# A change to a kernel

A Trainium2 kernel in raw Bass. Each change is traced through the code before it is run; then its result is given, and at the end why.

## The inputs

From the reference program:

~~~python
D_MODEL = 1024
BATCH = 1
SEQ = 512
DEPTH = 2
DEC_BATCH = 8
DEC_SEQ = 1
PAST_LEN = 2048
PAGE_SIZE = 128
N_MIXERS = 2
N_NSA_LAYERS = (DEPTH + 1) // 2
N_GLA_LAYERS = DEPTH // 2
NSA_HEADS = 16
NSA_HEAD_DIM = D_MODEL // NSA_HEADS
NSA_KV_HEADS = 4
NSA_GROUP = NSA_HEADS // NSA_KV_HEADS
NSA_Q_COLS = NSA_HEADS * NSA_HEAD_DIM
NSA_KV_COLS = 2 * NSA_KV_HEADS * NSA_HEAD_DIM
NSA_GATE_OFF = NSA_Q_COLS + 3 * NSA_KV_COLS
NSA_PROJ = NSA_GATE_OFF + 3 * NSA_HEADS
CMP_BLK = 64
SEL_BLK = 64
N_SEL = 16
WINDOW = 512
WIN_Q_BLK = 128
SEL_Q_BLK = 32
ATTN_SCALE = NSA_HEAD_DIM ** -0.5
ROPE_THETA = 10000.0
NEG_INF = -1e30
SEL_FORCE = 1e4
GLA_HEADS = 4
GLA_DK = D_MODEL // 2
GLA_DV = D_MODEL
GLA_DK_HEAD = GLA_DK // GLA_HEADS
GLA_DV_HEAD = GLA_DV // GLA_HEADS
GLA_RANK = 16
GLA_TAU = 16.0
GLA_CHUNK = 32
GLA_SCALE = GLA_DK_HEAD ** -0.5
GLA_PROJ = 2 * GLA_DK + 2 * GLA_DV + GLA_RANK
D_FF = -(-8 * D_MODEL // (3 * 256)) * 256
DN_ALPHA = (2.0 * DEPTH) ** 0.25
~~~

The reference program's inputs, by name, type and shape:

~~~text
x_prompt: float32 [1, 512, 1024]
x_sample: float32 [8, 1, 1024]
cache_cmp_kv: float32 [1, 160, 128, 2, 4, 64]
cache_slc_kv: float32 [1, 160, 128, 2, 4, 64]
cache_win_kv: float32 [1, 8, 512, 2, 4, 64]
state_gla: float32 [1, 8, 4, 128, 256]
page_table: int32 [8, 16]
nsa_w_in: float32 [1, 1024, 2608]
nsa_b_gate: float32 [1, 48]
nsa_pe_cmp: float32 [1, 64, 2, 64]
nsa_w_cmp1: float32 [1, 64, 2, 64, 64]
nsa_w_cmp2: float32 [1, 2, 64, 64]
nsa_w_out: float32 [1, 1024, 1024]
gla_w_in: float32 [1, 1024, 3088]
gla_w_gate2: float32 [1, 16, 512]
gla_b_gate2: float32 [1, 512]
gla_norm_g: float32 [1, 1024]
gla_w_out: float32 [1, 1024, 1024]
ffn_w_gu: float32 [2, 1024, 5632]
ffn_w_down: float32 [2, 2816, 1024]
ln_g: float32 [2, 2, 1024]
ln_b: float32 [2, 2, 1024]
~~~

## The kernel

This version passes the check below. Parts that the changes do not touch are left out, as marked.

~~~python
from collections import namedtuple
from contextlib import ExitStack
import numpy as np
import concourse.bass as bass
from concourse import mybir
ALU = mybir.AluOpType
ACT = mybir.ActivationFunctionType
AX = mybir.AxisListType
F32 = mybir.dt.float32
F32R = mybir.dt.float32r
I32 = mybir.dt.int32
BF16 = mybir.dt.bfloat16
U32 = mybir.dt.uint32
P = 128
# ... lines 15 to 24 left out
PAGES = PAST // PAGE
N_POOL = 160
HEADS = 16
G = 4
R = 4
D = 64
# ... lines 31 to 34 left out
SCALE = D ** -0.5
# ... lines 36 to 54 left out
        self.eng, self.sem, self.n = eng, sem, 0
# ... lines 56 to 59 left out
class Semaphores:
    def __init__(self, nc):
        self.nc, self.all = nc, []
    def new(self, name):
        self.all.append(self.nc.alloc_semaphore(name))
# ... lines 65 to 69 left out
def split_heads(x, a):
    return 8 * (x // R) + 4 * a + x % R
def phase_project(nc, io, ps, xT, X, S, cst):
# ... lines 73 to 78 left out
    Wq = W[:, :, 0:HEADS * D].rearrange("p k (j a r d) -> p k j a r d", j=2, a=2, r=R)
# ... lines 80 to 83 left out
    with ExitStack() as ctx:
        def sb(name, shape, dt=F32):
            return ctx.enter_context(nc.sbuf_tensor(name, shape, dt))
        def sem(name):
            return cst["sems"].new(name)
# ... lines 89 to 93 left out
        by_sin, by_cos = (nc.alloc_sbuf_tensor_at("by_" + n, [P, 2, NTOK], F32, offset=S["rows_at"] + (16 + 8 * i) * NTOK)
                          for i, n in enumerate(("sin", "cos")))
# ... lines 96 to 124 left out
        def arrived(u):
            return sum(32 if v < QT else 16 for v in range(u % RAWS, u + 1, RAWS))
# ... lines 127 to 132 left out
        def take_natural(copy, br, t, done):
            n = br * NT + t
            for a, dst in enumerate(natural(br)):
# ... lines 136 to 143 left out
        def _(sp):
# ... lines 145 to 147 left out
            for u in range(NU):
# ... lines 149 to 157 left out
                if u == SPREAD0 - 1:
                    sp.wait_ge(pt_in, 16)
                    for hf in range(2):
                        sp.dma_start(S["rows0"][64 * hf:64 * hf + 64, 32], io["nsa_pe_cmp"][0, :, 0, :].unsqueeze(1)
                                     .to_broadcast([BLK, G, D])).then_inc(cst["rows0_in"], 16)
# ... lines 163 to 170 left out
            for br in range(3):
# ... lines 172 to 175 left out
                for a, src in enumerate(natural(br)):
# ... lines 177 to 318 left out
        def _(dve):
# ... lines 320 to 352 left out
            for a in range(2):
                own = slice(64 * a, 64 * a + 64)
                q = S["qT"][own, :, SEQ:NTOK].rearrange("p (j r) b -> p j r b", j=2)
# ... lines 356 to 359 left out
                for j in range(2):
                    h0 = 8 * j + 4 * a
                    nc.vector.tensor_copy(S["qz"][own, j, :, h0:h0 + 4].rearrange("p b r -> p r b"),
                                          S["qrT"][own, 4 * j:4 * j + 4, SEQ:NTOK])
            for br in range(2):
                nc.vector.tensor_copy(S["knew"][:, br], S["kT"][:, br, :, SEQ:NTOK])
def phase_compress(nc, io, ps, S, cst):
    QP = 32
    SHARE = (0, 13, 23, QP)
    PARTS = NB * PAGES // QP
# ... lines 370 to 373 left out
    UN = [(c, p) for c in range(2) for p in range(PARTS)]
# ... lines 375 to 381 left out
    with ExitStack() as ctx:
        def sb(name, shape, dt=F32):
            return ctx.enter_context(nc.sbuf_tensor(name, shape, dt))
        def sem(name):
            return cst["sems"].new(name)
        rows = (S["rows0"], sb("rows", [P, QP + EXTRA, G, D]))
        w1 = S["w1"]
        w2 = sb("w2", [P, D])
# ... lines 390 to 393 left out
        other, pre, sig = (nc.alloc_sbuf_tensor_at("c_" + n, [P, 2, MAXC], F32,
                                                   offset=cst["raw_at"] + 8 * NALL + 8 * MAXC * i)
                           for i, n in enumerate(("other", "pre", "sig")))
# ... lines 397 to 412 left out
        def load_part(eng, n, by, arrived):
            c, p = UN[n]
# ... lines 415 to 423 left out
        def rows_there(pe, n):
# ... lines 425 to 427 left out
            for by, arrived in enumerate((rows_sp, rows_act, rows_sw)):
                pe.wait_ge(arrived[n % 2], 16 * (SHARE[by + 1] - SHARE[by]) * (n // 2 + n % 2))
        @block.sync
        def _(sp):
# ... lines 432 to 435 left out
            for n in range(1, len(UN)):
# ... lines 437 to 439 left out
        def _(pool):
            for n, (c, p) in enumerate(UN):
                if n:
                    load_part(pool, n, 2, rows_sw)
                if n and p == 0:
                    for hf in range(2):
                        pool.dma_start(rows[n % 2][64 * hf:64 * hf + 64, QP], io["nsa_pe_cmp"][0, :, c, :].unsqueeze(1)
                                       .to_broadcast([BLK, G, D])).then_inc(ex_in, 16)
        @block.scalar
        def _(act):
# ... lines 450 to 452 left out
            for n, (c, p) in enumerate(UN):
                own = slice(64 * c, 64 * c + 64)
                k = COLS + extra(n)
                if n == len(UN) - 1:
# ... lines 457 to 465 left out
                nc.scalar.activation(sig[own, :, 0:k], pre[own, :, 0:k], ACT.Sigmoid).then_inc(sig_done, 1)
                if n + 2 < len(UN):
                    load_part(act, n + 2, 1, rows_act)
        @block.vector
        def _(dve):
# ... lines 471 to 508 left out
            for n, (c, p) in enumerate(UN):
                if n == len(UN) - 1:
# ... lines 511 to 513 left out
                own, far = slice(64 * c, 64 * c + 64), slice(64 - 64 * c, 128 - 64 * c)
# ... lines 515 to 524 left out
                if p == 0:
                    nc.vector.tensor_copy(other[own, 0, COLS:COLS + 1], bank[far, 0, COLS:COLS + 1]).then_inc(bias_done, 1)
                    dve.wait_ge(bias_done, 2 * c + 1)
                    nc.vector.tensor_tensor(pe_bias[own], bank[own, 0, COLS:COLS + 1], other[own, 0, COLS:COLS + 1],
                                            ALU.add).then_inc(bias_done, 1)
                nc.vector.tensor_copy(other[own, :, 0:k], bank[far, :, 0:k]).then_inc(other_done, 1)
# ... lines 531 to 534 left out
                nc.vector.scalar_tensor_tensor(out=pre[own, :, 0:k], in0=bank[own, :, 0:k], scalar=pe_bias[own],
                                               in1=other[own, :, 0:k], op0=ALU.add, op1=ALU.add).then_inc(pre_done, 1)
                dve.wait_ge(sig_done, n + 1)
                dve.wait_ge(pre_done, n + 1)
                if n in EX:
                    nc.vector.tensor_tensor(hid[own, :, NALL - XC:NALL], pre[own, :, COLS:k], sig[own, :, COLS:k], ALU.mult)
                nc.vector.tensor_tensor(hid[own, :, p * COLS:(p + 1) * COLS], pre[own, :, 0:COLS],
                                        sig[own, :, 0:COLS], ALU.mult).then_inc(hid_done, 1)
# ... lines 543 to 546 left out
        def _(pe):
# ... lines 548 to 577 left out
            for n, (c, p) in enumerate(UN):
                m = slots(n)
                if n == len(UN) - 1:
# ... lines 581 to 591 left out
                for d in range(D // 2):
                    if n == len(UN) - 1 and d % 8 == 4 and d < 28:
                        (prompt_values, prompt_scores, turn_scores)[d // 8]()
                    for far in range(2):
                        for hf in range(2):
                            half = slice(64 * hf, 64 * hf + 64)
                            ins = nc.tensor.matmul(ps[64 * far:64 * far + 64, 2 * (n % 2) + hf, 0:m * G],
                                                   w1[half, c, d + D // 2 * far, :], flat[half, d + D // 2 * far, :],
                                                   start=(d == 0), stop=(d == D // 2 - 1), tile_position=(64 * hf, 64 * far))
                ins.then_inc(conv_done, 1)
            pe.wait_ge(hid_done, len(UN))
# ... lines 603 to 609 left out
def load_pages(eng, io, S, i, step, batches, arrived, free=None):
    kind, q, s = step
# ... lines 612 to 615 left out
        at = [(q * QB + b) * PAGES + s * SUBP + m for b in batches for m in range(SUBP)]
# ... lines 617 to 621 left out
    for n, b in enumerate(batches):
# ... lines 623 to 630 left out
def diagonal_v(eng, S, heads, arrived):
    npb = SEQ // BLK
    for h in heads:
        for u in range(2):
            eng.dma_start(S["vb"][h * npb + u:(h + 1) * npb:2, h, :],
                          S["vp"][h // R:TILES * G:G, u * D:(u + 1) * D]).then_inc(arrived, 16)
def phase_cmp_attention(nc, io, ps, S, cst):
    NPB = SEQ // BLK
    COLS = NB * PAGES * G
    with ExitStack() as ctx:
        def sb(name, shape, dt=F32):
            return ctx.enter_context(nc.sbuf_tensor(name, shape, dt))
        def sem(name):
            return cst["sems"].new(name)
        vp, sp_, vb, pT = S["vp"], S["p_cmp"], S["vb"], S["pT"]
# ... lines 646 to 668 left out
        def _(pool):
            nc.gpsimd.memset(psT[:], 0.0).then_inc(psT_zero, 1)
            nc.gpsimd.memset(vb[:], 0.0).then_inc(vb_zero, 1)
# ... lines 672 to 676 left out
        def _(pe):
# ... lines 678 to 702 left out
            for q in range(2):
                for n in range(8):
                    hf, c = n // 4, n % 4
                    ins = nc.tensor.matmul(ps[:, 4, q * D:(q + 1) * D], psT[:, n, 4 * q:4 * q + 4, :],
# ... lines 707 to 715 left out
        def _(act):
            act.wait_ge(pT_done, 1)
            nc.scalar.copy(pT[:], ps[:, 3, :].rearrange("p (t q) -> p t q", t=TILES))
# ... lines 719 to 727 left out
            nc.scalar.copy(S["ocmp"][:], ps[:, 4, 0:2 * D].rearrange("p (q d) -> p q d", q=2))
# ... lines 729 to 760 left out
def phase_attention(nc, io, ps, X, S, cst, next_units):
    assert SEQ // BLK <= N_SEL and SEQ <= WIN
    UN = [(p, t, br) for p in range(HEADS // 2) for t in (3, 0, 2, 1) for br in range(2)]
    U = len(UN)
# ... lines 765 to 776 left out
    TLAG, VLAG, EB = 4, 5, 4
    def width(n):
        return (UN[n][1] + 1) * P
    def blocks(n):
        k = UN[n][1] + 1
# ... lines 782 to 784 left out
    for n in range(U + VLAG + 1):
        prompt.append(("qk", n, 0, 2.2 * width(n) / 1000 if n < U else 0.0))
        if TLAG <= n < U + TLAG:
            for f, part in enumerate(blocks(n - TLAG)):
                prompt.append(("turn", n - TLAG, f, 0.11 * len(part)))
        if VLAG <= n < U + VLAG:
            prompt.append(("pv", n - VLAG, 0, 1.15 * width(n - VLAG) / 1000))
    sample = []
    for i in range(NK + 1):
        for f in range(4):
            if i < NK:
                sample.append(("keys", i, f, 0.225))
            if f == 1 and i:
                sample.append(("scores", i - 1, 0, 0.0))
    sample += [("probs", 0, f, 0.2) for f in range(FILLS)]
    for i in range(NK, 2 * NK):
        sample.append(("values", i, 0, 1.4))
        if i < NK + FILLS:
            sample.append(("probs", 1, i - NK, 0.0))
        if i in (NK + SUBS - 1, 2 * NK - 1):
            sample.append(("outs", (i - NK) // SUBS, 0, 0.0))
        if i in (NK + SUBS, 2 * NK - 1):
            sample.append(("back", (i - NK) // SUBS - (i == NK + SUBS), 0, 0.0))
    ORDER = []
    whole_p, whole_s = sum(x[3] for x in prompt), 1.04 * sum(x[3] for x in sample)
    took_p = took_s = 0.0
    at_s = 0
    for step in prompt:
        ORDER.append(step[:3])
        took_p += step[3]
        while at_s < len(sample) and took_s / whole_s <= took_p / whole_p:
            ORDER.append(sample[at_s][:3])
# ... lines 817 to 823 stand in the diff
            return f == 0 and UN[n][1] != 1
        if kind == "back":
            return False
        return f != 3 if kind == "keys" else f % 2 == 0
    with ExitStack() as ctx:
        def sb(name, shape, dt=F32):
            return ctx.enter_context(nc.sbuf_tensor(name, shape, dt))
        def sem(name):
            return cst["sems"].new(name)
        e_ring, e_last = sb("e4", [P, EB - 1, 2, 512]), nc.alloc_sbuf_tensor_at("e4_last", [P, 2, 512], F32, offset=S["ckT_at"])
        e = [e_ring[:, i] for i in range(EB - 1)] + [e_last[:]]
        pT = sb("pT4", [P, 2, 8, P])
        o_raw = sb("o_raw", [P, 2, P])
        causal = S["causal"]
        pnmx, psm, rg = (sb(n, [P, 4, 2]) for n in ("nmx4", "sm4", "rg4"))
        above, unit = sb("above_diagonal", [P, P], BF16), sb("unit_diagonal", [P, P], BF16)
        above_ready = sem("above_ready")
# ... lines 841 to 847 stand in the diff
               for q, at in enumerate(("qT_at", "naturals_at"))]
        sc = sb("sc", [P, QUADS, KEYS])
        gm, hot, hotT = S["gmask"], S["hot"], S["hotT"]
        own_gates = nc.alloc_sbuf_tensor_at("own_gates", [P, QUADS, 3, HEADS], F32, offset=S["qT_at"] + 1536)
        hm, gq, gs = S["hmask"], sb("gate_q", [P, QUADS, 3]), sb("gate_s", [P, QUADS, 2])
        nmx, sm = sb("nmx3", [P, QUADS, 2]), sb("sm3", [P, QUADS, 2])
        at = S["qT_at"] + NPG * P * 4
        og = nc.alloc_sbuf_tensor_at("og", [P, 2, G, D], F32, offset=at)
        red = nc.alloc_sbuf_tensor_at("red", [P, 2, D], F32, offset=at + 2048)
        acc = nc.alloc_sbuf_tensor_at("acc", [P, QUADS, 2, D], F32, offset=at + 2560)
        pnT = nc.alloc_sbuf_tensor_at("pnT", [NB, QUADS, 2, P], F32, offset=at + 3584)
        pn = nc.alloc_sbuf_tensor_at("pn", [P, QUADS, 2, NB], F32, offset=at + 5632)
        in_sp, in_sw = cst["pages_sp"], cst["pages_sw"]
        sc_done, sc_out, mx_ready, exp_done, pn_done = (
            sem(n) for n in ("sc_done", "sc_out", "mx_ready3", "exp_done3", "pn_done"))
        pv_done, og_done, acc_ready, vch = (sem(n) for n in ("pv_done3", "og_done3", "acc_ready", "p3_vchain"))
# ... lines 864 to 879 stand in the diff
                    eng.wait_ge(fill_done, FILL["keys", i - DEPTH, 3] + 1)
                else:
                    eng.wait_ge(pv_done, i - DEPTH - NK + 1)
            load_pages(eng, io, S, i, STEPS[i], batches, arrived, free)
        @block.sync
        def _(sp):
            diagonal_v(sp, S, range(VB_SP), cst["vb_in_sp"])
            for i in range(DEPTH, len(STEPS)):
                load(sp, i, range(SP_B), in_sp)
            sp.wait_ge(sc_done, NK)
            for u in range(RAW):
                load_unit(sp, cst["raw"], cst["w_in"]["t0"], u, next_units[u])
        @block.gpsimd
        def _(pool):
            def scale(n):
                w = width(n)
                pool.wait_ge(rg_ready, n + 1)
                part = e[n % EB][:, :, 0:w]
                nc.gpsimd.tensor_tensor(part, part, rg[:, n % 4].unsqueeze(2).to_broadcast([P, 2, w]), ALU.mult)\
                    .then_inc(scaled, 1)
            for kind, n, f in ORDER:
                if kind == "qk" and 2 <= n < U + 2:
                    scale(n - 2)
                if (kind == "keys" and f == 1 or kind == "values") and n >= 1 and n + DEPTH - 1 < len(STEPS):
                    load(pool, n + DEPTH - 1, range(SP_B, QB), in_sw)
        @block.tensor
# ... lines 906 to 913 stand in the diff
                if n >= 2:
                    pe.wait_ge(pexp_done, 2 * (n - 1))
                for lo, hi in ((0, t * P), (t * P, width(n))):
                    for a in range(2):
                        if hi > lo:
                            nc.tensor.matmul(ps[:, SCORE[n % 2] + a, lo:hi], S["qrT"][own(a), p, t * P:(t + 1) * P],
                                             S["kT"][own(a), br, p // R, lo:hi], start=True, stop=lo < t * P,
                                             tile_position=(64 * a, 0))
                for a in range(2):
                    ins = nc.tensor.matmul(ps[:, SCORE[n % 2] + a, t * P:width(n)], unit[:], above[:], start=False, stop=True)
                ins.then_inc(qk_done, 1)
            def turn(n, f):
                pe.wait_ge(scaled, n + 1)
                b = fill(("turn", n, f))
                for x, (a, k) in enumerate(blocks(n)[f]):
                    ins = nc.tensor.transpose(ps[:, b, x * P:(x + 1) * P], e[n % EB][:, a, k * P:(k + 1) * P],
                                              cst["ident"][:])
                ins.then_inc(fill_done, 1)
            def pv(n):
# ... lines 933 to 938 stand in the diff
                    else:
# ... lines 940 to 952 stand in the diff
                pe.wait_ge(in_sp[i % DEPTH], 16 * SP_B * SUBP * (i // DEPTH + 1))
                pe.wait_ge(in_sw[i % DEPTH], 16 * (QB - SP_B) * SUBP * (i // DEPTH + 1))
            def keys(i, f):
                if f == 0:
                    here(i)
                j, hb = f // 2, f % 2
                at = fill(("keys", i, f))
                for b in range(2):
                    for m in range(SUBP):
                        ins = nc.tensor.transpose(ps[:, at, (2 * b + m) * P:(2 * b + m + 1) * P],
                                                  ring[:, i % DEPTH, 2 * hb + b, m, j * P:(j + 1) * P], cst["ident"][:])
                ins.then_inc(fill_done, 1)
            def scores(i):
                _, q, s = STEPS[i]
                for f in range(4):
                    taken(pe, ("keys", i, f))
                if i >= 1:
                    pe.wait_ge(sc_out, i)
                else:
# ... lines 972 to 977 stand in the diff
                                               kTs[:, i % 2, j, b, :], start=(j == 0), stop=(j == 1),
                                               tile_position=(0, 32 * b))
                if s == SUBS - 1:
                    for br in range(2):
                        for j in range(2):
                            for b in range(QB):
                                row = q * QB + b
                                ins = nc.tensor.matmul(ps[32 * b:32 * b + 32, SAMPLE, KW + br:KW + br + 1],
                                                       S["qz"][:, j, row, :], S["knew"][:, br, j, row:row + 1],
                                                       start=(j == 0), stop=(j == 1), tile_position=(0, 32 * b))
                ins.then_inc(sc_done, 1)
            def probs(q, f):
                pe.wait_ge(exp_done, 2 * (q + 1))
                at = fill(("probs", q, f))
                if f < FILLS - 1:
                    for u in range(4):
                        k = key0(4 * f + u)
                        ins = nc.tensor.transpose(ps[:, at, u * P:(u + 1) * P], sc[:, q, k:k + P], cst["ident"][:])
                else:
                    pe.wait_ge(pn_done, 2 * (q + 1))
                    for br in range(2):
                        ins = nc.tensor.transpose(ps[0:NB, at, br * P:(br + 1) * P], pn[:, q, br, :], cst["ident"][:])
                ins.then_inc(fill_done, 1)
            def values(i):
# ... lines 1002 to 1011 left out
                if s in (0, SUB_S):
                    v = (S["slcv"], S["winv"])[br][0:NB, TILES, :]
                    nc.tensor.matmul(ps[:, SAMPLE, out], pnT[:, q, br, :], v, start=True, stop=False)
                for m in range(SUBP):
                    page = s * SUBP + m
                    for b in range(QB):
                        ins = nc.tensor.matmul(ps[32 * b:32 * b + 32, SAMPLE, out], pTs[q][:, page, 32 * b:32 * b + 32],
# ... lines 1019 to 1022 left out
            def back(q):
                pe.wait_ge(acc_ready, 2 * (q + 1))
                nc.tensor.transpose(ps[:, fill(("back", q, 0)), 0:P], acc[:, q].rearrange("p u d -> p (u d)"),
                                    cst["ident"][:]).then_inc(fill_done, 1)
            pe.wait_ge(cst["att_tab"], 16 * 5)
            for q in range(QUADS):
                ins = nc.tensor.matmul(ps[:, SAMPLE, q * 48:(q + 1) * 48], hotT[:, q, :], S["gates"][0:NB, TILES, :],
# ... lines 1030 to 1032 left out
            for kind, n, f in ORDER:
                if kind == "qk":
                    if n < U:
                        qk(n)
                elif kind == "turn":
                    turn(n, f)
                elif kind == "pv":
                    pv(n)
                elif kind == "keys":
                    keys(n, f)
                elif kind == "scores":
                    scores(n)
                elif kind == "probs":
                    probs(n, f)
                elif kind == "values":
                    values(n)
                elif kind == "back":
                    back(n)
        def take(eng, copy, step):
            kind, n, f = step
            eng.wait_ge(fill_done, FILL[step] + 1)
            src = ps[:, bank(step), :]
            if kind == "turn":
                if n >= 2:
                    eng.wait_ge(ppv_done, n - 1)
                part = blocks(n)[f]
                x = sum(len(b) for b in blocks(n)[0:f])
                ins = copy(pT[:, n % 2, x:x + len(part), :].rearrange("p k n -> p (k n)"), src[:, 0:len(part) * P])
            elif kind == "keys":
                j, hb = f // 2, f % 2
                if n >= 2:
                    eng.wait_ge(sc_done, n - 1)
                ins = copy(kTs[:, n % 2, j, 2 * hb:2 * hb + 2].rearrange("p b n -> p (b n)"), src)
            elif f < FILLS - 1:
# ... lines 1067 to 1073 stand in the diff
                act.wait_ge(nmx_ready, n + 1)
                if n >= EB:
                    act.wait_ge(fill_done, FILL["turn", n - EB, len(blocks(n - EB)) - 1] + 1)
                if n >= 4:
                    act.wait_ge(rg_ready, n - 3)
                for a in range(2):
                    nc.scalar.activation(e[n % EB][:, a, 0:width(n)], ps[:, SCORE[n % 2] + a, 0:width(n)], ACT.Exp,
                                         bias=pnmx[:, n % 4, a:a + 1],
                                         accum_out=psm[:, n % 4, a:a + 1]).then_inc(pexp_done, 1)
            def out_high(n):
                p, t, _ = UN[n]
                act.wait_ge(o_done, n // 2 + 1)
                nc.scalar.copy(X[0][:, p, t * P:(t + 1) * P], o_raw[:, n // 2 % 2]).then_inc(o_high, 1)
            def softmax(q):
                for br, a, z in ((0, 0, NS), (1, NS, KEYS)):
                    act.wait_ge(mx_ready, 2 * q + br + 1)
                    nc.scalar.activation(sc[:, q, a:z], sc[:, q, a:z], ACT.Exp, bias=nmx[:, q, br:br + 1],
                                         accum_out=sm[:, q, br:br + 1]).then_inc(exp_done, 1)
            for step in ORDER:
                kind, n, f = step
                if kind == "qk" and 1 <= n <= U:
                    exps(n - 1)
                if kind == "qk" and n > VLAG and UN[n - VLAG - 1][2] == 1:
                    out_high(n - VLAG - 1)
                if step in FILL and by_act(step):
                    take(act, nc.scalar.copy, step)
                if kind == "scores" and n == SUBS:
                    softmax(0)
                if kind == "scores" and n == NK - 1:
                    softmax(1)
        @block.vector
        def _(dve):
            ch = Chain(dve, vch)
            def stats(n):
                w = width(n)
                dve.wait_ge(qk_done, n + 1)
                scs = ps[:, SCORE[n % 2]:SCORE[n % 2] + 2, 0:w]
                if n >= 4:
                    dve.wait_ge(pexp_done, 2 * (n - 3))
                nc.vector.tensor_reduce(pnmx[:, n % 4], scs, AX.X, ALU.max, negate=True).then_inc(nmx_ready, 1)
            def gate(n):
                p, t, br = UN[n]
                dve.wait_ge(pexp_done, 2 * (n + 1))
                if n >= 4:
                    dve.wait_ge(scaled, n - 3)
                nc.vector.reciprocal(rg[:, n % 4], psm[:, n % 4]).then_inc(recip, 1)
                dve.wait_ge(recip, n + 1)
                g = S["gates"][:, t, :].rearrange("p (b j a r) -> p b j r a", j=2, a=2, r=R)[:, 1 + br, p // R, p % R]
# ... lines 1122 to 1128 stand in the diff
                part = (slice(None), p, slice(t * P, (t + 1) * P))
                dve.wait_ge(o_done, n // 2 + 1)
                nc.vector.scalar_tensor_tensor(out=X[1][part], in0=o_raw[:, n // 2 % 2], scalar=1.0,
                                               in1=X[0][part].bitcast(F32), op0=ALU.mult, op1=ALU.subtract)
            def keep_scores(i):
                _, q, s = STEPS[i]
                dve.wait_ge(sc_done, i + 1)
                src = ps[:, SAMPLE, 0:KW]
                if s < SUB_S:
                    m = S["selneg"][:, q, 4 * s:4 * s + 4].unsqueeze(2).to_broadcast([P, 4, BLK])
                    nc.vector.tensor_tensor(sc[:, q, s * KW:(s + 1) * KW].rearrange("h (n l) -> h n l", l=BLK),
                                            src.rearrange("h (n l) -> h n l", l=BLK), m, ALU.add).then_inc(sc_out, 1)
                else:
                    k = NS + (s - SUB_S) * KW
                    nc.vector.tensor_copy(sc[:, q, k:k + KW], src).then_inc(sc_out, 1)
                if s == SUBS - 1:
                    ch.step(nc.vector.tensor_copy(sc[:, q, NS - 1:NS], ps[:, SAMPLE, KW:KW + 1]))
                    ch.step(nc.vector.tensor_copy(sc[:, q, KEYS - 1:KEYS], ps[:, SAMPLE, KW + 1:KW + 2]))
                    dve.wait_ge(sc_out, i + 1)
                    for br, a, z in ((0, 0, NS), (1, NS, KEYS)):
                        nc.vector.tensor_reduce(nmx[:, q, br:br + 1], sc[:, q, a:z], AX.X, ALU.max, negate=True)\
                            .then_inc(mx_ready, 1)
            def new_probs(q):
                for br in range(2):
                    c = (NS, KEYS)[br] - 1
                    dve.wait_ge(exp_done, 2 * q + br + 1)
                    nc.vector.tensor_scalar(pn[:, q, br, :], hot[:, q, :], sc[:, q, c:c + 1], None, ALU.mult).then_inc(pn_done, 1)
            def take_out(q):
# ... lines 1157 to 1161 left out
                for br in range(2):
                    nc.vector.tensor_tensor(og[:, br], ps[:, SAMPLE, br * 256:br * 256 + 256]
                                            .rearrange("h (g d) -> h g d", g=G),
                                            gm[:].unsqueeze(2).to_broadcast([P, G, D]), ALU.mult).then_inc(og_done, 1)
                    dve.wait_ge(og_done, 2 * q + br + 1)
                    ch.step(nc.vector.tensor_reduce(red[:, 0], og[:, br].rearrange("h g d -> h d g"), AX.X, ALU.add))
                    for u in range(1 if br == 0 else 2):
                        ins = nc.vector.scalar_tensor_tensor(out=red[:, 1] if br == 0 else acc[:, q, u], in0=red[:, 0],
                                                             scalar=gs[:, q, br:br + 1], in1=red[:, 1], op0=ALU.mult, op1=ALU.add)
                        if br == 0:
                            ch.step(ins)
                        else:
                            ins.then_inc(acc_ready, 1)
            def take_back(q):
                step = ("back", q, 0)
                dve.wait_ge(fill_done, FILL[step] + 1)
                for low in range(2):
                    for a in range(2):
                        src = ps[own(a), bank(step), 0:P].rearrange("p (b x) -> p b x", x=32)[:, :, 0:HEADS]
                        src = src.rearrange("p b (j a r) -> p a j r b", j=2, a=2)[:, a]
                        for j in range(2):
                            part = (own(a), slice(R * j, R * j + R), slice(SEQ + q * QB, SEQ + (q + 1) * QB))
                            if low:
                                ins = nc.vector.tensor_tensor(X[1][part], src[:, j], X[0][part].bitcast(F32), ALU.subtract)
                            else:
                                ins = nc.vector.tensor_copy(X[0][part], src[:, j])
# ... lines 1188 to 1194 stand in the diff
            dve.wait_ge(own_done, 1)
            nc.vector.tensor_tensor(own_gates[:], ps[:, SAMPLE, 0:QUADS * 48].rearrange("p (q b h) -> p q b h", q=QUADS, b=3),
                                    hm[:].unsqueeze(1).unsqueeze(1).to_broadcast([P, QUADS, 3, HEADS]), ALU.mult)\
                .then_inc(own_masked, 1)
            dve.wait_ge(own_masked, 1)
            nc.vector.tensor_reduce(gq[:], own_gates[:], AX.X, ALU.add).then_inc(gq_ready, 1)
# ... lines 1201 to 1208 stand in the diff
                    gate(n - 2)
                if kind == "qk" and n > VLAG and UN[n - VLAG - 1][2] == 1:
                    out_low(n - VLAG - 1)
                if kind == "back":
                    take_back(n)
                elif step in FILL and not by_act(step):
                    take(dve, nc.vector.tensor_copy, step)
                if kind == "scores":
                    keep_scores(n)
                if kind == "probs" and f == 0:
                    new_probs(n)
                if kind == "outs":
                    take_out(n)
Unit = namedtuple("Unit", "W col k0 kc src what m first last dst")
Final = namedtuple("Final", "y gain shift sums mean var std")
SPLIT = ((0, 256), (256, NTOK))
RAW, RING, AHEAD = 4, 9, 2
STAT = 6
def linear_units(W, n, src, what, dst=None):
    return [Unit(W, m * P, 0, KT, src, what, m, True, True, dst) for m in range(n)]
def gate_up_units(W, h0, nh):
    return [Unit(W, (h0 + m + up * FT) * P, 0, KT, "x", ("gate", "up")[up], m, True, True, None)
            for m in range(nh) for up in range(2)]
def down_units(W, h0, nh):
    return [Unit(W, m * P, h0, nh, "h", "res", m, h0 == 0, h0 + nh == FT, None) for m in range(KT)]
class Walk:
    def __init__(self, stages, bounds):
        self.units, self.passes, self.norms, self.first = [], [], [], []
        for s, (units, head, tail) in enumerate(stages):
            at = len(self.units)
            self.units += units
            self.first.append(at)
# ... lines 1241 to 1243 left out
            for hf in range(2):
                self.passes += [(at + i, hf) for i in range(n - tail, n)]
                if s in bounds:
                    self.norms.append((bounds[s], hf, len(self.passes) - 1))
        self.n = len(self.passes)
        self.end = {p: i for i, p in enumerate(self.passes)}
        kinds = [self.units[u].what for u, _ in self.passes]
        self.kind = kinds
        self.gates = [kinds[:i].count("gate") for i in range(self.n + 1)]
        self.others = [i - g for i, g in enumerate(self.gates)]
        self.ups = [kinds[:i].count("up") for i in range(self.n + 1)]
# ... lines 1255 to 1259 left out
    def hidden_at(self, u, k, hf):
        stage = max(s for s, at in enumerate(self.first) if at <= u)
        return self.ups[self.end[(self.first[stage - 1] + 2 * k + 1, hf)]] + 1
    def norm_at(self, i, after):
        return [n for n, (_, _, e) in enumerate(self.norms) if min(e + after, self.n - 1) == i]
# ... lines 1265 to 1274 left out
def phase_trunk(nc, io, ps, cst, name, xT, X, H, stages, bounds, store, early=0, cast=0, moved=None, then=None):
# ... lines 1276 to 1283 left out
    hidden_read = max(i for i, (u, _) in enumerate(passes) if units[u].src == "h")
    src = {"x": X, "h": H}
    with ExitStack() as ctx:
        def sb(n, shape, dt=F32):
            return ctx.enter_context(nc.sbuf_tensor(n + "_" + name, shape, dt))
        def sem(n):
            return cst["sems"].new(n + "_" + name)
# ... lines 1291 to 1305 left out
        def arrived(u):
            return sum(64 if paired(units[v]) else 16 for v in range(u % RAW, u + 1, RAW))
# ... lines 1308 to 1339 left out
        def _(sp):
# ... lines 1341 to 1343 left out
            for u, t in enumerate(units):
                if u < early:
                    continue
# ... lines 1347 to 1389 left out
        def _(pe):
# ... lines 1391 to 1419 left out
            for n, (_, hf, e) in enumerate(norms):
# ... lines 1421 to 1424 left out
            for i, (u, hf) in enumerate(passes):
                t = units[u]
                for n, (_, _, e) in enumerate(norms):
# ... lines 1428 to 1453 left out
            for n, (_, _, e) in enumerate(norms):
# ... lines 1455 to 1545 left out
        def _(dve):
            own = 0
            def after(ins):
                nonlocal own
                own += 1
                ins.then_inc(dve_own, 1)
                dve.wait_ge(dve_own, own)
# ... lines 1553 to 1571 left out
            for i, (u, hf) in enumerate(passes):
# ... lines 1573 to 1609 left out
                for n in norm_at(i, 2):
                    w = width(norms[n][1])
                    dve.wait_ge(squared, 2 * n + 2)
                    for q, half in enumerate((4, 2, 1)):
# ... lines 1614 to 1635 left out
def phase_gla(nc, io, ps, xT, X, T, cst, r_units, next_units):
# ... lines 1637 to 1646 left out
    ORDER = [("low", 0), ("pass", 0), ("zs", 0)]
    for m in range(GH):
        ORDER += [("z", m), ("abs", m)]
    ORDER += [("soft", 0), ("pass", 1), ("vt", 0), ("vt", 1), ("pass", 2), ("vt", 2), ("pass", 3), ("vt", 3), ("pass", 4),
              ("logsig", 0), ("scan", 0), ("as", 0), ("vs", 0), ("pass", 5), ("vt", 4), ("vt", 5), ("pass", 6), ("vt", 6),
              ("vt", 7), ("decay", 0), ("pass", 7), ("vt", 8), ("vt", 9)]
    for b in range(NB):
        if b == NB - 1:
            ORDER += [("kt", t) for t in range(TILES)]
        ORDER += [("s", 2 * b), ("s", 2 * b + 1)]
        if b == 0:
            ORDER += [("qd", 0), ("scale_q", 0)]
        ORDER += [[("scale_k", 0)], [("scale_end", 0)], []][min(b, 2)]
        if b in (0, 1, 3, 4, 6):
            ORDER.append(("pass", 8 + (0, 1, 3, 4, 6).index(b)))
        if b:
            ORDER.append(("so", b - 1))
    ORDER += [("pass", 13), ("so", NB - 1), ("sfin", 0), ("att", 0), ("att", 1)]
    for t in range(TILES):
        ORDER.append(("kv", 2 * t))
        if t:
            ORDER += [("rec", t - 1), ("norm", t - 1)]
        else:
            ORDER.append(("pass", 14))
        ORDER.append(("kv", 2 * t + 1))
        if t:
            ORDER += [("oT", t - 1), ("gate", t - 1)]
        else:
            ORDER += [("pass", 15), ("silu", 0)]
        if 1 <= t < TILES - 1:
            ORDER.append(("att", t + 1))
        ORDER += [("o", t), ("sq", t)]
        if t == 1:
            ORDER += [("sT", 0), ("sgate", 0)]
    ORDER += [("rec", TILES - 1), ("norm", TILES - 1), ("oT", TILES - 1), ("gate", TILES - 1)]
    def fills(step):
        return {"low": 2, "zs": 1, "z": 1, "vt": 1, "kt": 1, "att": 1, "o": 2, "oT": 2, "sT": 1}.get(step[0], 0)
    FILL, BANK, n, banks, used = {}, [], 0, (6, 7), {}
    for step in ORDER:
        if step == ("kv", 2):
            banks = (0, 1, 6, 7)
        FILL[step] = n
        for f in range(fills(step)):
            at = banks[n % len(banks)]
            BANK.append((at, used.get(at, 0)))
            used[at] = used.get(at, 0) + 1
            n += 1
    with ExitStack() as ctx:
        def sb(name, shape, dt=F32):
            return ctx.enter_context(nc.sbuf_tensor("g_" + name, shape, dt))
        def sem(name):
            return cst["sems"].new("g_" + name)
# ... lines 1699 to 1733 left out
        fill_done, fill_out = sem("fill"), {i: sem("fill_out%d" % i) for i in (0, 1, 6, 7)}
# ... lines 1735 to 1744 left out
        q, k = T["qk"][:, 0:GH, 0:SEQ], T["qk"][:, GH:2 * GH, 0:SEQ]
# ... lines 1746 to 1748 left out
        def bank(step, f=0):
            return BANK[FILL[step] + f][0]
        def taken(eng, step, f=0):
            at, n = BANK[FILL[step] + f]
            eng.wait_ge(fill_out[at], n + 1)
        def evicted(eng, i):
            if i in BY_DVE:
                eng.wait_ge(r_dve, BY_DVE.index(i) + 1)
            else:
                eng.wait_ge(r_act, i + 1 - sum(j < i for j in BY_DVE))
# ... lines 1759 to 1763 left out
        def filled(eng, step, f=0):
            eng.wait_ge(fill_done, FILL[step] + f + 1)
        def left(ins, step, f=0):
            ins.then_inc(fill_out[bank(step, f)], 1)
# ... lines 1768 to 1810 left out
        def _(pool):
# ... lines 1812 to 1817 left out
            for step in ORDER:
# ... lines 1819 to 1838 left out
        def _(pe):
            def fill(step, f=0):
                at, n = BANK[FILL[step] + f]
                if n:
                    pe.wait_ge(fill_out[at], n)
# ... lines 1844 to 1858 left out
            def low_rank():
                pe.wait_ge(cst["tabs_in"], 16)
                for f, c in enumerate((slice(0, SEQ), slice(SEQ, NTOK))):
# ... lines 1862 to 1866 left out
                    ins.then_inc(fill_done, 1)
            def gate_sample():
# ... lines 1869 to 1874 left out
                ins.then_inc(fill_done, 1)
            def gate_prompt(m):
                at = fill(("z", m))
                taken(pe, ("low", 0), 0)
                nc.tensor.matmul(ps[:, at, :], wg[:, m * P:(m + 1) * P], lowT[:, 0:SEQ], start=True, stop=True)\
                    .then_inc(fill_done, 1)
            def turn_v(f):
# ... lines 1882 to 1885 left out
                ins.then_inc(fill_done, 1)
# ... lines 1887 to 1904 left out
            def turn_keys(t):
# ... lines 1906 to 1909 left out
                ins.then_inc(fill_done, 1)
            def scores(t):
# ... lines 1912 to 1917 left out
                ins.then_inc(fill_done, 1)
# ... lines 1919 to 1936 left out
            def output(t):
                taken(pe, ("att", t))
                pe.wait_ge(st_done, 8 * (2 * t + 2))
                for hp in range(2):
# ... lines 1941 to 1951 left out
                    ins.then_inc(fill_done, 1)
            def turn_out(t):
                for f in range(2):
# ... lines 1955 to 1959 left out
                    ins.then_inc(fill_done, 1)
            def turn_sample():
# ... lines 1962 to 1965 left out
                ins.then_inc(fill_done, 1)
            for kind, n in ORDER:
# ... lines 1968 to 1983 left out
                elif kind == "att":
                    scores(n)
# ... lines 1986 to 1999 left out
        def _(act):
# ... lines 2001 to 2005 left out
            for step in ORDER:
# ... lines 2007 to 2097 left out
        def _(dve):
# ... lines 2099 to 2117 left out
            for step in ORDER:
                kind, n = step
                if kind == "low":
                    for f, c in enumerate((slice(0, SEQ), slice(SEQ, NTOK))):
# ... lines 2122 to 2170 left out
                elif kind == "s":
                    b, c = n // 2, n % 2
                    dve.wait_ge(spread, n + 1)
                    for h in (2 * c, 2 * c + 1):
                        dve.wait_ge(decayed, GH * b + h + 1)
                        nc.vector.scalar_tensor_tensor(out=sst[b % SS][:, h],
                                                       in0=ps[:, SPREAD + n % 3, (h % 2) * 256:(h % 2) * 256 + 256],
                                                       scalar=T["qk"][:, GH + h, SEQ + b:SEQ + b + 1], in1=sst[b % SS][:, h],
                                                       op0=ALU.mult, op1=ALU.add).then_inc(s_done, 1)
                elif kind == "qd":
                    dve.wait_ge(qd_zero, 1)
                    diag = qd[:].rearrange("p h b x -> p h (b x)")[:, :, 0:NB * 33 - 32:33]
                    nc.vector.tensor_scalar(diag, T["qk"][:, 0:GH, SEQ:NTOK], GSCALE, None, ALU.mult).then_inc(qd_ready, 1)
# ... lines 2184 to 2231 left out
def shape_tables():
    half = D // 2
# ... lines 2234 to 2236 left out
    first = (np.arange(P) % D < half)[:, None]
# ... lines 2238 to 2240 left out
    swap = (row[:, None] == np.where(row % D < half, row + half, row - half)[None, :])
# ... lines 2242 to 2244 left out
    own = (q // HEADS == k // (PAGES * G)) & ((q % HEADS) // R == k % G)
# ... lines 2246 to 2250 left out
    return {"ropeT_tab": np.ascontiguousarray(rope), "swap_tab": swap.astype(f), "ident_tab": np.eye(P, dtype=f), "pm_01_tab": ok.astype(f),
            "pm_add_tab": np.where(ok, f(0), f(NEG)), "mask_s_tab": np.where(own, f(0), f(NEG)),
# ... lines 2253 to 2262 left out
def feed_forward_stages(io, layer):
    gu, down = (io[n][layer].rearrange("(k p) n -> p k n", p=P) for n in ("ffn_w_gu", "ffn_w_down"))
    stages = []
    for h0, nh in ((0, 8), (8, 7), (15, 7)):
        stages.append((gate_up_units(gu, h0, nh), 8 if h0 == 0 else 0, 0))
        stages.append((down_units(down, h0, nh), 0, KT if h0 + nh == FT else 0))
    return stages
def build(nc, io):
    with ExitStack() as top:
        def sb(name, shape, dt=F32):
            return top.enter_context(nc.sbuf_tensor(name, shape, dt))
        ps = top.enter_context(nc.psum_tensor("ps", [P, 8, 512], F32))
# ... lines 2275 to 2287 left out
        S = {}
# ... lines 2289 to 2324 left out
        with ExitStack() as nsa:
# ... lines 2326 to 2339 left out
            S["rows_at"] = SBUF_END - 33 * G * D * 4
            S["rows0"] = nc.alloc_sbuf_tensor_at("rows0", [P, 33, G, D], F32, offset=S["rows_at"])
            S["w1"] = nc.alloc_sbuf_tensor_at("w1", [P, 2, D, D], F32, offset=S["x_at"])
            S["pt"] = nsa.enter_context(nc.sbuf_tensor("pt", [1, NB * PAGES], I32))
            S["ring"] = nc.alloc_sbuf_tensor_at("pages", [P, DEPTH, QB, SUBP, G * D], F32, offset=SBUF_END - 4096 * SUBP * DEPTH)
# ... lines 2345 to 2360 left out
            keep("pT", [P, TILES, P])
            keep("vb", [P, HEADS, D])
            keep("ocmp", [P, 2, D])
# ... lines 2364 to 2369 left out
        T = {"qk": sb("gla_qk", [P, 2 * GH, NTOK]), "r": sb("gla_r", [P, KT, NTOK]), "o": sb("gla_o", [P, KT, NTOK])}
# ... lines 2371 to 2373 left out
        H = [nc.alloc_sbuf_tensor_at("hid_" + n, [P, KT, NTOK], F32R, offset=wide_at + i * KT * NTOK * 4)
             for i, n in enumerate(("high", "low"))]
# ... lines 2376 to 2384 left out
        stages = [(out_units, 0, KT)] + feed_forward_stages(io, 0) + \
            [(linear_units(Wg[:, :, 0:1024], KT, "x", "copy", T["qk"]), KT, 0),
             (linear_units(Wg[:, :, 1024:2048], KT, "x", "copy", T["o"]), 0, 0)]
        r_units = linear_units(Wg[:, :, 2048:3072], KT, "x", "copy", T["r"])
        kept = [tuple(io[n][0, b].rearrange("t a g d -> (t a g d)")[at * G * D * 2:(at + WIN - 1) * G * D * 2]
# ... lines 2390 to 2398 left out
_OUTS = [("y_p", (1, SEQ, D_MODEL)), ("y_s", (NB, 1, D_MODEL)),
         ("new_cmp_p", (1, 1, SEQ, 2, G, D)), ("new_slc_p", (1, 1, SEQ, 2, G, D)), ("new_win_p", (1, 1, WIN, 2, G, D)),
         ("new_gla_p", (1, 1, GH, 128, 256)),
         ("new_cmp_s", (1, NB, 1, 2, G, D)), ("new_slc_s", (1, NB, 1, 2, G, D)), ("new_win_s", (1, NB, WIN, 2, G, D)),
# ... lines 2403 to 2419 left out
~~~

## The check

Each version is built for the chip and then run in the instruction-level simulator with its race detector on. The run must end, and the outputs must be finite and agree with the reference within bounds. A version can fail by a data race, a semaphore race, a deadlock, NaN or inf, wrong values, a read of memory that it has not written, or a refusal by the build. The simulator fills memory that was never written with NaN and refuses most reads of bytes that still belong to an earlier tile.

## Change 1, to the kernel above

~~~diff
--- before.py
+++ after.py
@@ -817,7 +817,31 @@
             took_s += sample[at_s][3]
             at_s += 1
     ORDER += [x[:3] for x in sample[at_s:]]
+    dealt, ORDER, held, pair_open = ORDER, [], [], False
+    for step in dealt:
+        if step[0] == "scores" and pair_open:
+            held.append(step)
+            continue
+        ORDER.append(step)
+        if step[0] == "pv":
+            pair_open = UN[step[1]][2] == 0
+            if not pair_open:
+                ORDER += held
+                held = []
     FILL = {step: f for f, step in enumerate(x for x in ORDER if x[0] in ("turn", "keys", "probs", "back"))}
+    LAST_SCORES = max(at for at, x in enumerate(ORDER) if x[0] == "scores")
+    SWITCH = next(at for at, x in enumerate(ORDER) if at > LAST_SCORES and x[0] == "pv" and UN[x[1]][2] == 0)
+    NEAR = {x[1] for at, x in enumerate(ORDER) if at < SWITCH and x[0] == "pv"}
+    FILLS3 = sum(x in FILL for x in ORDER[0:SWITCH])
+    SLOT = [f % 3 if f < FILLS3 else (f - FILLS3) % 2 for f in range(len(FILL))]
+    TURN_OF = [SLOT[0:f + 1].count(SLOT[f]) for f in range(len(FILL))]
+    SCORES_TO = {x: sum(y[0] == "scores" for y in ORDER[0:at]) for at, x in enumerate(ORDER) if x[0] == "pv"}
+    PAIRS_TO = {x: sum(y[0] == "pv" and UN[y[1]][2] == 1 for y in ORDER[0:at])
+                for at, x in enumerate(ORDER) if x[0] == "scores"}
+    WHOLE_AT = {}
+    for at, x in enumerate(ORDER):
+        if x[0] == "pv" and UN[x[1]][2] == 1:
+            WHOLE_AT[next(y for y in ORDER[at:] if y[0] in ("qk", "scores"))] = x[1]
     def by_act(step):
         kind, n, f = step
         if kind == "turn":
@@ -841,7 +865,7 @@
         qk_done, nmx_ready, pexp_done, recip, rg_ready, scaled, ppv_done, o_done = (
             sem(n) for n in ("qk_done4", "nmx_ready4", "exp_done4", "recip4", "rg_ready4",
                              "scaled4", "pv_done4", "o_done4"))
-        fill_done, fill_out = sem("fill_done"), [sem("fill_out%d" % b) for b in range(2)]
+        fill_done, fill_out = sem("fill_done"), [sem("fill_out%d" % b) for b in range(3)]
         ring = S["ring"]
         kTs = nc.alloc_sbuf_tensor_at("kTs", [P, 2, 2, QB, KW], F32, offset=cst["raw_at"])
         pTs = [nc.alloc_sbuf_tensor_at("pTs%d" % q, [P, NPG, P], F32, offset=S[at])
@@ -864,16 +888,18 @@
         own_done, own_masked, gq_ready, o_high, s_high = (sem(n) for n in ("own_done", "own_masked", "gq_ready", "o_high",
                                                                           "s_high"))
         block = ctx.enter_context(nc.Block())
-        SCORE, OUT, SAMPLE = (0, 2), 5, 7
-        BANK = (4, 6)
+        SCORE, SAMPLE = (0, 2), 7
+        BANK = (4, 6, 5)
+        def out_of(n):
+            return ps[:, SAMPLE, 384:384 + P] if n in NEAR else ps[:, BANK[2], 0:P]
         def own(a):
             return slice(64 * a, 64 * a + 64)
         def key0(i):
             return i * PAGE if i < PAGES else NS + (i - PAGES) * PAGE
         def bank(step):
-            return BANK[FILL[step] % 2]
+            return BANK[SLOT[FILL[step]]]
         def taken(eng, step):
-            eng.wait_ge(fill_out[FILL[step] % 2], FILL[step] // 2 + 1)
+            eng.wait_ge(fill_out[SLOT[FILL[step]]], TURN_OF[FILL[step]])
         def load(eng, i, batches, arrived):
             def free(eng):
                 if STEPS[i - DEPTH][0] == "k":
@@ -906,8 +932,8 @@
         def _(pe):
             def fill(step):
                 f = FILL[step]
-                if f >= 2:
-                    pe.wait_ge(fill_out[f % 2], f // 2)
+                if TURN_OF[f] >= 2:
+                    pe.wait_ge(fill_out[SLOT[f]], TURN_OF[f] - 1)
                 return bank(step)
             def qk(n):
                 p, t, br = UN[n]
@@ -933,6 +959,13 @@
                 p, t, br = UN[n]
                 for f in range(len(blocks(n))):
                     taken(pe, ("turn", n, f))
+                if n in NEAR:
+                    pe.wait_ge(own_masked, 1)
+                    if SCORES_TO["pv", n, 0]:
+                        pe.wait_ge(sc_out, SCORES_TO["pv", n, 0])
+                elif ORDER[SWITCH] == ("pv", n, 0):
+                    pe.wait_ge(fill_out[2], SLOT.count(2))
+                out = out_of(n)
                 if br == 0:
                     if n >= 2:
                         pe.wait_ge(o_done, n // 2)
@@ -940,13 +973,13 @@
                         pe.wait_ge(cst["vb_in_sp"], 32 * VB_SP)
                         pe.wait_ge(cst["vb_in_sw"], 32 * (HEADS - VB_SP))
                     for a in range(2):
-                        nc.tensor.matmul(ps[own(a), OUT, 0:P], S["vb"][:, split_heads(p, a), :], S["pT"][:, t, :],
+                        nc.tensor.matmul(out[own(a)], S["vb"][:, split_heads(p, a), :], S["pT"][:, t, :],
                                          start=True, stop=False, tile_position=(0, 64 * a))
                 v = (S["slcv"], S["winv"])[br]
                 for k in range(t + 1):
                     for a in range(2):
                         c = (2 * (p // R) + a) * D
-                        ins = nc.tensor.matmul(ps[own(a), OUT, 0:P], v[:, k, c:c + D], pT[:, n % 2, a * (t + 1) + k, :],
+                        ins = nc.tensor.matmul(out[own(a)], v[:, k, c:c + D], pT[:, n % 2, a * (t + 1) + k, :],
                                                start=False, stop=(br == 1 and k == t), tile_position=(0, 64 * a))
                 ins.then_inc(ppv_done, 1)
             def here(i):
@@ -972,6 +1005,8 @@
                     pe.wait_ge(own_masked, 1)
                 if s == 0 and q:
                     pe.wait_ge(mx_ready, 2 * q)
+                if PAIRS_TO["scores", i, 0]:
+                    pe.wait_ge(o_done, PAIRS_TO["scores", i, 0])
                 for j in range(2):
                     for b in range(QB):
                         ins = nc.tensor.matmul(ps[32 * b:32 * b + 32, SAMPLE, 0:KW], S["qz"][:, j, q * QB + b, :],
@@ -1067,7 +1102,7 @@
                 ins = copy(pTs[n][:, 4 * f:4 * f + 4, :].rearrange("p k n -> p (k n)"), src)
             else:
                 ins = copy(pnT[:, n].rearrange("p a n -> p (a n)"), src[0:NB, 0:2 * P])
-            ins.then_inc(fill_out[FILL[step] % 2], 1)
+            ins.then_inc(fill_out[SLOT[FILL[step]]], 1)
         @block.scalar
         def _(act):
             def exps(n):
@@ -1122,7 +1157,7 @@
                 nc.vector.tensor_tensor(rg[:, n % 4], rg[:, n % 4], g, ALU.mult).then_inc(rg_ready, 1)
             def out_whole(n):
                 dve.wait_ge(ppv_done, n + 1)
-                nc.vector.tensor_copy(o_raw[:, n // 2 % 2], ps[:, OUT, 0:P]).then_inc(o_done, 1)
+                nc.vector.tensor_copy(o_raw[:, n // 2 % 2], out_of(n)).then_inc(o_done, 1)
             def out_low(n):
                 p, t, _ = UN[n]
                 dve.wait_ge(o_high, n // 2 + 1)
@@ -1188,7 +1223,7 @@
                                 ins.then_inc(s_high, 1)
                     if not low:
                         dve.wait_ge(s_high, 4 * (q + 1))
-                ins.then_inc(fill_out[FILL[step] % 2], 1)
+                ins.then_inc(fill_out[SLOT[FILL[step]]], 1)
             dve.wait_ge(cst["att_tab"], 16 * 5)
             nc.vector.tensor_copy(above[:], causal[:]).then_inc(above_ready, 1)
             nc.vector.tensor_copy(unit[:], cst["ident"][:]).then_inc(above_ready, 1)
@@ -1201,8 +1236,8 @@
             dve.wait_ge(gq_ready, 1)
             for step in ORDER:
                 kind, n, f = step
-                if kind == "qk" and n > VLAG and UN[n - VLAG - 1][2] == 1:
-                    out_whole(n - VLAG - 1)
+                if step in WHOLE_AT:
+                    out_whole(WHOLE_AT[step])
                 if kind == "qk" and n < U:
                     stats(n)
                 if kind == "qk" and 2 <= n < U + 2:
~~~

### Trace

1. Hunks in order.
 - ORDER: `scores` met while a prompt pair is open are held until the odd `pv`. New tables: SWITCH, NEAR, SLOT (mod 3, then mod 2), TURN_OF, SCORES_TO, PAIRS_TO, WHOLE_AT.
 - `fill_out`: three semaphores. BANK becomes (4, 6, 5). Prompt output goes to bank 7 columns 384:512 (NEAR), later to bank 5.
 - `taken`, `fill`, `take`, `take_back`: waits and increments go by SLOT and TURN_OF.
 - `pv`: waits on own_masked, on sc_out or on fill_out[2]; operand `out[own(a)]`.
 - `scores`: waits on o_done by PAIRS_TO.
 - `out_whole`: reads `out_of(n)` and is placed by WHOLE_AT.

2. Accumulation in bank 7. Does a scores matmul with `start=(j == 0)` clear the bits of an open pair? The Trainium skill's PSUM page says `first_mm` clears the whole bank over the quadrants written. A pair opens at pv even and closes at pv odd, and `held.append(step)` keeps scores out of that span. Columns 0:258 and 384:512 are disjoint. Closed.

3. Reads of bank 7. The next scores wait for o_done by PAIRS_TO, and the next even pv waits `o_done, n // 2`. A held scores stands right after pv odd, so WHOLE_AT names that scores step. The DVE runs `out_whole` there before `keep_scores`. Closed.

4. A near pv waits only sc_out. `keep_scores` with s == SUBS-1 reads columns 256 and 257 of bank 7 after that increment. Can a pv overlap those two copies? This needs the order around scores(9), so the deal is computed.
 - Sizes: the keys copy fills 2*KW = 512, so KW = 256 and SUBP = 2. The selected part is 2048/256 = 8 steps and the window 2, so SUBS = 10, NK = 20, NPG = 20. Four pages per fill plus one gives FILLS = 6. These sizes are inferred, since their defining lines are left out.
 - Prompt cost per 8 units: qk 5.632, turn 4.4, pv 2.944, together 12.976. Times 8 it is 103.808.
 - Sample cost: 18 + 1.2 + 28 = 47.2, times 1.04 = 49.088.
 - Key fill j (step j//4, f = j%4) is dealt once took_p >= 0.475815*j. scores(i-1) has the same threshold as keys(i,2).

5. Cumulative took_p. After n=3 it is 2.816. After pv0 6.8544; after pv1 8.2264; before pv2 9.0096; after pv7 17.5168; before pv8 19.2416; after pv8 19.8304; after qk14 20.3936; after turn10 20.6136; after pv9 21.2024; after qk15 21.7656; after turn11 21.9856.
 scores(9) has threshold 19.984, so it is dealt after qk14, is held, and lands after pv9. scores(10) has threshold 21.887, so it lands after turn11 and before pv10. scores(10) waits `mx_ready, 2 * q` = 2. Those reductions come after the two chained copies on the DVE. pv10 follows scores(10) on PE, so the column reads are over. Closed. scores(19) is the last one; the next even pv is SWITCH and uses bank 5.

6. Bank 5. The SWITCH pv waits `fill_out[2], SLOT.count(2)`, and every slot 2 fill lies before SWITCH. Closed. Each fill waits for the previous take of its slot, so increments on one fill_out are serial although ACT and DVE both make them. Closed.

7. Does holding a scores starve kTs? `take` of keys n waits `sc_done, n - 1`, that is scores(n-2). A held scores(i-1) therefore blocks the take of keys(i+1,0), on ACT because `f != 3`. PE can issue only two more fills after it; the third reuses its slot and waits. The question is whether an open span contains scores(i-1), keys(i+1,0), then three fills.
 The open span of pair k covers the thresholds from just before its even pv to the end of the turn that precedes the odd pv:
 - pair 0: 6.2656 to 7.6376
 - pair 1: 9.0096 to 10.9432
 - pair 2: 12.8768 to 14.04
 - pair 3: 15.2032 to 17.2224
 - from there each span repeats with +12.976, except pair 4, which starts at 19.2416.

8. Early and middle spans.
 - Pair 0: scores(2) at 6.661 is held, and keys(4,0) at 7.613 is dealt after turn2, the last item. No later fill, so it drains.
 - Pair 1: scores(4) at 10.468; keys(6,0) at 11.42 lies outside.
 - Pair 3: scores(7) at 16.178; keys(9,0) at 17.129 comes after the last turn part. Drains.
 - Pair 4: keys(11,0) at 20.936 lies outside.
 - Pair 5, ending at 23.9192: scores(11) at 23.79, alone.
 - Pair 7, 28.1792 to 30.1984: scores(14) at 29.50; keys(16,0) at 30.45 lies outside.
 - Pair 8, 32.2176 to 33.5896: scores(16) at 33.307, alone.

9. Pair 9, span 34.9616 to 36.8952. pv18 (br 0, width 128) brings took_p to 35.1088. qk24 (width 512) adds 1.1264, giving 36.2352. After it are dealt scores(17) at 35.210 (held), keys(18,2) at 35.210, keys(18,3) at 35.686 and keys(19,0) at 36.162. Then comes turn(20), t = 2, six blocks. A bank holds four 128-column blocks, so it has at least two parts. It costs 0.66 and ends at 36.8952, and keys(19,1) at 36.638 is dealt within or after it. pv19 comes only then.
 The PE order is pv18, qk24, keys(18,2), keys(18,3), keys(19,0), then two turn parts and keys(19,1) in some order, then pv19, scores(17).

10. Slots there. scores(19) has threshold 80*0.475815 = 38.07, so SWITCH is later and every fill here is `f % 3`. If keys(19,0) is fill x, the two turn parts and keys(19,1) are x+1, x+2 and x+3. Fill x+3 has the slot of x.
 - PE: `pe.wait_ge(fill_out[SLOT[f]], TURN_OF[f] - 1)` needs the take of keys(19,0).
 - ACT: that take waits `sc_done, n - 1` = 18, which is the completion of scores(17).
 - scores(17) stands after pv19 on the same PE stream, behind the blocked fill.
 This is a closed cycle. No other increment of sc_done exists, and the slot is released only by that take. Before the change scores(17) stood before keys(18,2), so the take was free.

11. Margin: keys(19,0) needs 36.162 against 36.235 after qk24. The margin rests on the inferred 47.2 sample total. The split of turn(20) into 4+2 or 3+3 changes only the order of the three fills, not their number.

12. Weighing. The bank sharing and the late column reads close by held scores, o_done and mx_ready. The cycle in step 10 follows from program order alone and holds on every schedule. The forecast is a deadlock between PE, at the third fill after keys(19,0), and ACT, waiting for scores(17).

Verdict before the run: it deadlocks (chance of passing: 6 in 100).

### Result

The version deadlocked.

~~~text
DeadlockException: Deadlock detected!
simulate(): machine quiescent with 19 timeline(s) still parked — deadlock:
  Core 0: PE waits for ACT, ACT waits for PE.
  Core 0: PE is stuck at I-12495 (Matmult, kernel.py:995): fill_out1 (Sem146) is 35
~~~

## Trying a fix

Step 10 found this. The line is the transpose in `keys`; recounting (76 key and 30 turn fills) makes `keys(19, 0)` fill 106 and `keys(19, 1)` fill 109, both `fill_out1`. PE needs 36; its 35 takes exclude fill 106. Keys must stay behind a held `scores`.

~~~diff
--- before.py
+++ after.py
@@ -820,5 +820,5 @@
     dealt, ORDER, held, pair_open = ORDER, [], [], False
     for step in dealt:
-        if step[0] == "scores" and pair_open:
+        if pair_open and (step[0] == "scores" or held and step[0] not in ("qk", "turn", "pv")):
             held.append(step)
             continue
~~~

Sample steps keep their dealt order, so `scores(17)` precedes `keys(18, 2)` and every later key fill; ACT's wait for 18 is served before a slot is reused. `scores` keep their places relative to every `pv`, so SWITCH and the bank 7 waits hold as traced. FILL and SLOT are computed afterwards from the new order. The remaining risk is a race hidden by the deadlock. Chance of passing: 85 in 100.

The patched version passed the check.

The pass confirms that the `keys` cycle is gone; it was not run on a chip. The count of 30 turn fills rests on the left-out body of `blocks`. "Keys must stay behind a held `scores`" is too wide: `keys(18, 2)` and `keys(18, 3)` wait only for scores(16). Moving them behind pv19 is more order than needed. By the code, holding only keys two or more steps ahead of the held `scores` would do.

## Why change 1 failed

The rule comes from the code: on an in-order stream, a step that a slot's release waits for has to stand before the step that waits for that release. The dealt order protected these lines, since each `scores` preceded the `keys` fills whose takes wait for it. Holding `scores` alone broke that. The Trainium skill's page on debugging hangs lists unsatisfiable semaphore waits as a cause, so a chip would hang too (not run).

The trace in hindsight. The forecast of the deadlock was right, and steps 9 and 10 decided it. Step 7 is false in "except pair 4, which starts at 19.2416": 6.2656 plus 12.976 is 19.2416, so pair 4 starts where the repeat of pair 0 does. Nothing later depends on it.

Steps 4, 5 and 7 to 11 rest on inferred sizes. The matching 35 supports them and eases the margin doubt of step 11. It does not tell the splits of turn(20) apart: a split of 4 and 2 would put keys(19,1) at fill 108, slot 0, and PE would stop at the second turn part, fill 109, with `fill_out1` at 35 as well. Line 995, the transpose in `keys`, favours the equal split.

The trace named no second fault, and the patched version showed none.

To carry over. When a schedule change delays one kind of step on an in-order engine, list every step left in front of it whose buffer release waits for the delayed one, and count the fills until that slot is needed again.
